# A change to a kernel

A Trainium2 kernel in raw Bass. Each change is traced through the code before it is run; then its result is given, and at the end why.

## The inputs

From the reference program:

~~~python
D_MODEL = 1024
BATCH = 1
SEQ = 256
DEPTH = 2
CHUNK = 64
Q_BLOCK = 128
MLA_HEADS = 8
MLA_NOPE = 64
MLA_ROPE = 32
MLA_V = 64
Q_LORA = 384
KV_LORA = 256
ROPE_THETA = 10000.0
SB_HEADS = 8
SB_DIM = 64
C_HEADS = 16
C_DIM = 64
LEFT_CHUNKS = 8
BAND = (LEFT_CHUNKS + 1) * CHUNK
REL_CLIP = 256
D_FF = -(-8 * D_MODEL // (3 * 256)) * 256
EVEN_IN = Q_LORA + KV_LORA + MLA_ROPE + 3 * SB_HEADS * SB_DIM
MIX_EVEN = MLA_HEADS * MLA_V + SB_HEADS * SB_DIM
MIX_ODD = C_HEADS * C_DIM
N_EVEN = (DEPTH + 1) // 2
N_ODD = DEPTH // 2
RMS_EPS = 1e-6
DEPTH_2 = 1
HEAD_DIM = 64
W_BR = D_MODEL // 2
N_BRANCH = 3
H_A = W_BR // HEAD_DIM
MOBA_BLOCK = 256
MOBA_TOPK = 3
MOBA_QCHUNK = 32
DIL_PAIRS = ((128, 1), (512, 4), (2048, 16))
N_DIL = len(DIL_PAIRS)
H_B = W_BR // HEAD_DIM
DIL_QCHUNK = 64
H_C = W_BR // HEAD_DIM
KV_C = 2
SWA_WINDOW = 128
N_BUCKETS = 32
REL_MAX_DIST = 2048
H_TOT = H_A + N_DIL * H_B + H_C
OFF_A = 0
OFF_B = H_A
OFF_C = H_A + N_DIL * H_B
EPS = 1e-6
def setup_inputs(seed=0):
    out = dict(first_inputs(seed))
    for name, value in second_inputs(seed + 1).items():
        if name != "x":
            out[name + "_2"] = value
    return out
def setup_inputs(seed=0):
    import zlib
    import numpy as np
    out = dict(_drawn_inputs(seed))
    spreads = {}
    factors = {'ev_g_cq': 8.0,
     'ev_g_ckv': 6.355,
     'od_rel_bias': 4.66,
     'ln_g_2': 8.0,
     'qk_g_2': 8.0,
     'sinks_2': 189.834,
     'rel_bias_2': 2.863}
    for name, (base, spread) in spreads.items():
        noise = np.random.default_rng([zlib.crc32(name.encode()), seed]).standard_normal(out[name].shape)
        drawn = base * np.exp(spread * noise) if base else spread * noise
        out[name] = __import__('jax').numpy.asarray(drawn.astype(out[name].dtype))
    for name, factor in factors.items():
        out[name] = (out[name] * factor).astype(out[name].dtype)
    return out
~~~

## The kernel

This version passes the check below. Parts that the changes do not touch are left out, as marked.

~~~python
import math
from contextlib import ExitStack
import numpy as np
import concourse.bass as bass
from concourse import mybir
P = 128
TB = 2
S = TB * P
D = 1024
KT = D // P
FF = 2816
FT = 256
NF = FF // FT
UNIT = 2048
RING = 3
HD = 64
MLA_QK = 96
BR = 512
REL = 383
MASKED = -1e30
# ... lines 21 to 32 left out
        self.unit = 0
        self.slot = 0
        self.chunk = 0
        self.pair = 0
        self.turn = 0
        self.bank = 0
        self.proj = 0
        self.written = 0
    def next_unit(self):
        self.unit = self.unit + 1
        self.slot = (self.slot + 1) % RING
def build_program(nc, x, w_in0, g_cq, w_uq, g_ckv, w_ukv, w_out0, w_qkv, rel_band, w_out1, g_mix, g_ffn,
# ... lines 45 to 50 left out
    with ctx:
        def sb(name, shape, dt=f32):
            return ctx.enter_context(nc.sbuf_tensor(name, shape, dt))
        def sem(name):
            return ctx.enter_context(nc.semaphore(name))
        h = sb("h", [P, TB, D])
        uT_hi = sb("uT_hi", [P, KT, S], f32r)
        uT_lo = sb("uT_lo", [P, KT, S], f32r)
        oT_hi = sb("oT_hi", [P, KT, S], f32r)
        oT_lo = sb("oT_lo", [P, KT, S], f32r)
        w_raw = sb("w_raw", [P, RING, UNIT])
        w_hi = sb("w_hi", [P, RING, UNIT], f32r)
        w_lo = sb("w_lo", [P, RING, UNIT], f32r)
        bias = sb("bias", [P, 4, 8, S])
        qkv = sb("qkv", [P, 3, TB, BR])
        qkT = sb("qkT", [P, 4, 512])
# ... lines 67 to 78 left out
        eps = sb("eps", [P, 1])
        stat = sb("stat", [P, 5, 16])
        negmax8 = sb("negmax8", [P, TB, 8])
# ... lines 82 to 88 stand in the diff
        flat_bias = bias[:, :, :, :].rearrange("p a b c -> p (a b c)")
        flat_heads = heads[:, :, :, :].rearrange("p a b c -> p (a b c)")
        flat_qkv = qkv[:, :, :, :].rearrange("p a b c -> p (a b c)")
# ... lines 92 to 117 left out
        acc = [ctx.enter_context(nc.psum_tensor(f"acc{i}", [P, 512], f32)) for i in range(4)]
        pair_ps = ctx.enter_context(nc.psum_tensor("pair_ps", [P, 2, 512], f32))
        turn_ps = ctx.enter_context(nc.psum_tensor("turn_ps", [P, 2, 512], f32))
        qkT_ps, out_ps = acc[2], acc[3]
# ... lines 122 to 138 left out
        lo_done = sem("lo_done")
        unit_used = sem("unit_used")
        blk0_done = sem("blk0_done")
        acc_read = sem("acc_read")
        turned = sem("turned")
# ... lines 144 to 148 left out
        dve_self = sem("dve_self")
# ... lines 150 to 154 left out
        qkT_done = sem("qkT_done")
        qkT_read = sem("qkT_read")
# ... lines 157 to 159 left out
        prob_done = sem("prob_done")
# ... lines 161 to 167 left out
        out_read = sem("out_read")
        proj_done = sem("proj_done")
# ... lines 170 to 177 left out
        band_ready = sem("band_ready")
# ... lines 179 to 182 left out
        def since(e, s, v):
            if isinstance(v, int) and v <= 0:
                return
            e.wait_ge(s, v)
        def key_cols(blk):
            return (slice(0, 128), slice(128, 256)) if blk == 0 else (slice(128, 384), slice(0, 256))
        def back(cols):
            return slice(S - cols.stop, S - cols.start)
        block = ctx.enter_context(nc.Block())
        @block.sync
        def _(sp):
# ... lines 194 to 196 left out
            def load(parts):
                since(sp, lo_done, n.unit - (RING - 1))
                for dst, src in parts:
                    sp.dma_start(dst, src).then_inc(raw_full[n.slot], 32 // len(parts))
                n.next_unit()
            def rows(w, kt0, nkt, cols):
                return w[kt0 * P:(kt0 + nkt) * P, cols].rearrange("(k p) c -> p k c", p=P)
            def view(nkt, width):
                return w_raw[:, n.slot, 0:nkt * width].rearrange("p (k c) -> p k c", k=nkt)
            def chunk_units(w, nkt, cols, width):
                for kt0 in range(0, nkt, 4):
                    m = min(4, nkt - kt0)
                    load([(view(m, width), rows(w, kt0, m, cols))])
# ... lines 210 to 217 left out
            def down_unit(layer, c):
                src = w_down[layer][bass.ds(c * FT, FT), :].rearrange("(k p) c -> p k c", p=P)
                load([(view(2, D), src)])
            def swiglu_units(layer):
# ... lines 222 to 225 left out
                with sp.Fori(2, NF) as c:
                    n.unit = u0 + (c - 2) * 3
                    step_units(layer, c)
                    down_unit(layer, c - 1)
# ... lines 230 to 243 stand in the diff
                chunk_units(w_uq, 3, slice(384 * i, 384 * i + 384), 384)
            for i in range(2):
                chunk_units(w_ukv, 2, slice(512 * i, 512 * i + 512), 512)
# ... lines 247 to 254 stand in the diff
                chunk_units(w_in2, KT, slice(512 * i, 512 * i + 512), 512)
            u0 = n.unit
            with sp.Fori(0, 3) as g:
# ... lines 258 to 266 left out
            for i in range(3):
                for half in range(2):
                    c0 = 8448 + D * i + 512 * half
# ... lines 270 to 277 left out
        def _(pool):
            pool.memset(eps[:, :], EPS).then_inc(eps_set, 1)
            pool.memset(ones, 1.0).then_inc(eps_set, 1)
            for dst, src in ((onehot[:, :], bucket_onehot), (dist_m, dist_mask),
# ... lines 282 to 284 left out
                pool.dma_start(dst, src).then_inc(consts, 16)
# ... lines 286 to 304 left out
        def _(pe):
# ... lines 306 to 308 left out
            def tokens(blk):
                return slice(blk * P, blk * P + P)
# ... lines 311 to 343 left out
            def proj_half(kts, blk, first, last, ahead=0):
# ... lines 345 to 356 left out
                if blk == 1:
                    done.then_inc(unit_used, 1)
                    n.next_unit()
            def proj_unit(kts, first, last):
                for blk in range(TB):
                    proj_half(kts, blk, first, last)
            def turn(tile, nkt, banks):
                for k in range(nkt):
                    for blk in range(TB):
                        c0 = (k % 2) * S + blk * P
                        done = transpose(banks[k // 2][:, c0:c0 + P], tile(k, blk), ident[:, :])
                    if k % 2 or k == nkt - 1:
                        done.then_inc(turned, 1)
                        n.bank = n.bank + 1
            def turn_stream(norm):
                for blk in range(TB):
# ... lines 373 to 376 left out
                    for kt in range(KT):
                        c0 = (kt % 2) * S + blk * P
                        done = transpose(stream_banks[norm][kt // 2][:, c0:c0 + P], h[:, blk, P * kt:P * kt + P], ident[:, :])
                        if blk == 1 and kt % 2:
                            done.then_inc(turned, 1)
# ... lines 382 to 384 left out
            def turn_pair(kind, t, banks=(0,)):
                qkT_ps = qk_banks[banks[t % len(banks)]]
                since(pe, qkT_read, n.turn - min(t, len(banks) - 1))
# ... lines 388 to 394 stand in the diff
            def turn_heads(tile, t, bank):
                for i in range(4):
                    done = transpose(bank[0:MLA_QK, P * i:P * i + P], tile[:, i % 2, 2 * t + i // 2, :], ident[:, :])
                done.then_inc(qkT_done, 1)
                n.turn = n.turn + 1
            def logits(kind, t, pair0, turn0):
                pe.wait_ge(qkT_read, turn0 + (t + 1))
                since(pe, logit_read, pair0 + t)
                for j in range(2):
# ... lines 404 to 410 stand in the diff
            def turn_probs(kind, t, pair0):
                if kind == "mla" or kind == "band":
# ... lines 413 to 422 left out
            def values(kind, t, pair0):
                pe.wait_ge(prT_act, pair0 + (t + 1))
# ... lines 425 to 431 stand in the diff
                    if kind != "last":
                        o = out_ps[HD * j:HD * j + HD, 0:S]
                        mm(o[:, 0:128], v0, pr[:, 0:128], start=True, stop=True)
# ... lines 435 to 442 left out
            def attention_step(kind, s, pair0, turn0, lag=1):
                if s < 4:
                    logits(kind, s, pair0, turn0)
                if lag <= s < 4 + lag:
                    turn_probs(kind, s - lag, pair0)
                if lag < s:
                    values(kind, s - lag - 1, pair0)
# ... lines 450 to 472 stand in the diff
            def project_and_attend(widths, kind, qk, copied):
                pair0, turn0 = n.pair, n.turn
                s = 0
                for width in widths:
                    for k0 in (0, 4):
                        def between(blk, s=s):
# ... lines 479 to 486 left out
                        if s == 1:
                            turn_pair(kind, 3)
                        if s < 5:
# ... lines 490 to 504 stand in the diff
                    mm(acc[2][0:40, 0:REL], tabT[:, :], onehot[:, :], start=True, stop=True).then_inc(tab_done, 1)
                def stick_turns(t0, copied):
                    def run():
                        pe.wait_ge(acc_read, copied)
                        if t0 == 0:
                            pe.wait_ge(rel_ready, 1)
                        else:
                            pe.wait_ge(turned_lo, n.bank)
                        for j in range(2):
                            turn_tokens(t0 + j, side_banks[j])
# ... lines 515 to 517 left out
                def sb_probs(t):
                    return lambda: turn_probs("sb", t, 0)
                def sb_values(t):
                    def run():
                        pe.wait_ge(acc_read, 10)
                        values("sb", t, 0)
                    return run
                def turn_cq():
                    pe.wait_ge(acc_read, 4)
                    pe.wait_ge(qkT_read, 2)
                    turn(lambda k, blk: cq[:, blk, P * k:P * k + P], 3, side_banks)
                def turn_ckv():
                    pe.wait_ge(acc_read, 8)
                    pe.wait_ge(qkT_read, 3)
                    turn(lambda k, blk: ckv[:, blk, P * k:P * k + P], 2, side_banks)
                def turn_queries(t):
                    def run():
                        if t < 2:
                            pe.wait_ge(qk_ready, 1)
                            pe.wait_ge(logit_read, 4)
                        turn_mla(q_mla, t, t)
                    return run
                def turn_keys(t):
                    pe.wait_ge(acc_read, 16 if t < 2 else 18)
                    turn_mla(k_mla, t, 4 + t)
                def turn_mla(tile, t, i):
                    before = {3: 1, 4: 2, 5: 3, 6: 6, 7: 7}
# ... lines 545 to 563 stand in the diff
                chunk_of(512, (sb_logits(1),), none, (turn_cq,), (sb_probs(0),))
# ... lines 565 to 575 stand in the diff
                turn_keys(0)
                pe.wait_ge(acc_read, 18)
                pe.wait_ge(out_read, 2)
# ... lines 579 to 581 left out
                pe.wait_ge(out_read, 4)
# ... lines 583 to 586 left out
                pe.wait_ge(qkT_read, 12)
# ... lines 588 to 596 left out
                pe.wait_ge(out_read, 6)
# ... lines 598 to 602 left out
                pe.wait_ge(out_read, 8)
                out_piece(0, 1, (1,), first=True).then_inc(unit_used, 1)
                out_piece(1, 1, (1,)).then_inc(unit_used, 1)
                out_piece(2, 1).then_inc(unit_used, 1)
# ... lines 607 to 610 left out
            def swiglu():
                n0, b0 = n.written, n.bank
                def step_unit(c, k0):
# ... lines 614 to 621 left out
                    done.then_inc(unit_used, 1)
# ... lines 623 to 630 left out
                def step(c, first):
                    step_unit(c, 0)
                    turn_hidden(c - 1)
                    step_unit(c, 4)
                    down(c - 1, first, False)
# ... lines 636 to 648 left out
            transpose(acc[3][0:32, 64:104], tab, ident[0:40, 0:40]).then_inc(tables_T, 1)
            turn_stream(MIX0)
            first_mixer()
# ... lines 652 to 662 stand in the diff
            project((512, 512, 512))
            u0, c0, p0, t0 = n.unit, n.chunk, n.pair, n.turn
# ... lines 665 to 672 left out
            for i in range(3):
# ... lines 674 to 677 left out
                for half in range(2):
                    if i or half:
                        chunk(uT_hi, uT_lo, KT, 512)
                    pe.wait_ge(turned_lo, n.bank)
# ... lines 682 to 685 left out
            pe.wait_ge(acc_read, n.chunk * 2)
            pe.wait_ge(turned_lo, n.bank)
# ... lines 688 to 691 left out
            pe.wait_ge(turned_lo, n.bank)
# ... lines 693 to 695 left out
        def _(act):
# ... lines 697 to 715 left out
            def link(ins):
                own[0] = own[0] + 1
                ins.then_inc(act_self, 1)
                act.wait_ge(act_self, own[0])
# ... lines 720 to 726 left out
            def slot_step(width=UNIT, ahead_exists=True):
                if ahead_exists:
                    round_unit(2, width)
                n.next_unit()
                n.raw_local += 1
# ... lines 732 to 774 left out
            def scale_of(blk, sign=1):
                i = 5 if sign > 0 else 6
                return norms[:, n.norm, i, blk:blk + 1]
            def copy_block(blk, copies):
                if blk == 0:
                    act.wait_ge(blk0_done, n.chunk + 1)
                else:
                    act.wait_ge(unit_used, n.unit)
                for i, (dst, src, func, scale) in enumerate(copies):
                    done = activation(dst, src, func, scale=scale)
                done.then_inc(acc_read, 1)
# ... lines 786 to 791 left out
            def copy_pair(kind, t, pair0, banks=(0,)):
                qkT_ps = qk_banks[banks[t % len(banks)]]
                act.wait_ge(qkT_done, n.turn + 1)
                if kind == "last":
                    activation(qkT[:, t, 0:S], qkT_ps[:, 0:S], ACT.Copy, scale=g_now[:, 0:1])
                    activation(qkT[:, t, S:2 * S], qkT_ps[:, S:2 * S], ACT.Copy,
                               scale=g_now[:, 1:2]).then_inc(qkT_read, 1)
                else:
                    activation(qkT[:, t, :], qkT_ps[:, :], ACT.Copy).then_inc(qkT_read, 1)
# ... lines 801 to 808 left out
            def exponentiate(kind, t, pair0, head0):
                act.wait_ge(max_done, pair0 + (t + 1) - 4)
                pr = logit[:, t % 3, :, :]
# ... lines 812 to 818 stand in the diff
            def copy_probs(t, pair0):
                act.wait_ge(prT_done, pair0 + (t + 1))
                activation(prT[:, t % 2, 0, :], turn_ps[:, 0, 0:384], ACT.Copy).then_inc(prT_act, 1)
            def round_outputs(t, pair0, kt0):
                act.wait_ge(out_done, pair0 + (t + 1))
                activation(oT_hi[:, kt0 + t, :], out_ps[:, 0:S], ACT.Copy).then_inc(out_hi, 1)
            def attention_step(kind, s, pair0, head0, kt0=None):
                if kt0 is not None and 3 <= s:
                    round_outputs(s - 3, pair0, kt0)
                if 1 <= s < 5:
# ... lines 829 to 849 stand in the diff
                for done in chunks:
                    for _ in range(2):
# ... lines 852 to 857 left out
            def project_and_attend(chunks, kind, head0=0, gains=None, prefetch=(UNIT,) * 6, after={}, kt0=None):
# ... lines 859 to 862 left out
                for s in range(6):
# ... lines 864 to 871 left out
                    if s == 1:
                        copy_pair(kind, 3, pair0)
                    if s % 2 and s < 2 * len(chunks) - 1:
# ... lines 875 to 904 stand in the diff
                                         acc[blk][:, 0:384], ACT.Copy, scale_of(blk))])
                    return run
                def ukv_copy(i):
                    def run(blk):
                        src = acc[blk][:, :].rearrange("p (n c) -> p n c", c=128)
                        copy_part(blk, [(k_mla[:, blk, 4 * i:4 * i + 4, 0:HD], src[:, :, 0:HD], ACT.Copy, scale_of(blk)),
# ... lines 911 to 920 stand in the diff
                    for blk in range(TB):
                        activation(square_flat[:, 0:width], tile[:, blk, 0:width], ACT.Square, scale=width ** -0.5,
                                   accum_out=norms[:, norm, 0, blk:blk + 1]).then_inc(squared, 1)
                        n.squares += 1
                        act.wait_ge(squared, n.squares)
# ... lines 926 to 932 stand in the diff
                for t in range(2):
                    turned_copy(qkT[:, t, :], side_banks[t])
# ... lines 935 to 938 left out
                slot_step(1152)
                mean_squares(CQ, cq, 384)
# ... lines 941 to 947 stand in the diff
                slot_step()
                copy_probs(1, 0)
# ... lines 950 to 966 left out
                copy = uq_copy(0)
# ... lines 968 to 972 left out
                copy = uq_copy(1)
# ... lines 974 to 1010 left out
            def copy_qkv(i):
                def done():
                    if i < 2:
                        since(act, qkT_done, n.turn)
                    else:
                        since(act, out_done, n.used)
                    copy_chunk(plain(lambda blk: qkv[:, i, blk, :]))
                return done
# ... lines 1019 to 1061 left out
                def step(c):
                    slot_step()
                    split_hidden(c - 1)
                    slot_step()
                    gate(c)
                    slot_step()
# ... lines 1068 to 1088 left out
            activation(gain_T[:, :], acc[3][:, 0:GAIN_ROWS], ACT.Copy).then_inc(gains_set, 1)
            activation(tabT[:, :], acc[3][0:32, 64:104], ACT.Copy).then_inc(gains_set, 1)
# ... lines 1091 to 1099 left out
            first_mixer()
            stream_norm(FFN0)
            scaled_by(FFN0)
# ... lines 1103 to 1113 stand in the diff
            act.wait_ge(gains_merged, 1)
            stream_norm(FINAL, LN2)
            for blk in range(TB):
# ... lines 1117 to 1122 left out
            u0, c0, p0, t0, local0, base0 = n.unit, n.chunk, n.pair, n.turn, n.raw_local, n.raw_base
            own0, s0, q0, r0 = own[0], n.sums, n.squares, n.roots
# ... lines 1125 to 1134 left out
            def sigmoid():
                act.wait_ge(acc_read, n.chunk * 2)
# ... lines 1137 to 1149 left out
                def run():
                    act.wait_ge(comb_d, i + 1)
                    activation(comb[:, lo:hi, :, :], comb[:, lo:hi, :, :], ACT.Exp).then_inc(comb_a, 1)
# ... lines 1153 to 1181 left out
        def _(dve):
# ... lines 1183 to 1186 left out
            def link(ins):
                own[0] = own[0] + 1
                ins.then_inc(dve_self, 1)
                dve.wait_ge(dve_self, own[0])
# ... lines 1191 to 1195 left out
            def slot_step(width=UNIT, ahead_exists=True):
                if ahead_exists:
                    split_unit(2, width)
                n.next_unit()
# ... lines 1200 to 1241 left out
            def add_projection():
                n.proj += 1
                for blk in range(TB):
                    if blk == 0:
                        dve.wait_ge(proj_done, n.proj)
                    else:
                        dve.wait_ge(unit_used, n.unit)
# ... lines 1249 to 1253 left out
            def maxima(kind, t, pair0, head0, bias_of):
                pr = logit[:, t % 3, :, :]
# ... lines 1256 to 1258 left out
                for blk in range(TB):
                    cols, mask_cols = key_cols(blk)
                    done = v.scalar_tensor_tensor(pr[:, :, cols][:, :, ::-1], pair_ps[:, :, cols][:, :, ::-1], scale,
                                                  bias_of(t, mask_cols), ALU.mult, ALU.add)
# ... lines 1263 to 1269 stand in the diff
                pr = logit[:, t % 3, :, :]
                dve.wait_ge(logit_done, t + 1)
                since(dve, prT_done, t - 2)
                for blk in range(TB):
                    cols, mask_cols = key_cols(blk)
# ... lines 1275 to 1278 left out
            def stick_left(t):
                dve.wait_ge(keep_done, t + 1)
                for blk in range(TB):
                    cols = key_cols(blk)[0]
# ... lines 1283 to 1287 left out
            def stick_weights(t):
                pr = logit[:, t % 3, :, :]
                v.tensor_tensor(pr, pr, sticks[t % 2], ALU.mult).then_inc(prob_done, 1)
            def copy_probs(t, pair0):
                dve.wait_ge(prT_done, pair0 + (t + 1))
# ... lines 1293 to 1303 stand in the diff
                v.tensor_tensor(oT_lo[:, kt0 + t, :], out_ps[:, 0:S],
                                oT_hi[:, kt0 + t, :].bitcast(f32), ALU.subtract).then_inc(out_read, 1)
            def token_outputs(t, pair0, head0):
                dve.wait_ge(out_done, pair0 + (t + 1))
                o = out_ps[:, 0:S].rearrange("p (b n d) -> p b n d", b=TB, n=2)
                v.tensor_scalar_mul(heads[:, :, bass.ds(head0 + 2 * t, 2), :], o, 1.0).then_inc(out_read, 1)
                if t == 3:
# ... lines 1311 to 1338 stand in the diff
                for s in range(6):
                    slot_step(prefetch[s])
                    if s in after_unit:
                        after_unit[s]()
                    if s in done:
                        done[s]()
            def project_and_attend(units, kind, head0=0, bias_of=None, done={}, prefetch=(UNIT,) * 6, after_unit={}):
                for s in range(6):
                    if s < units:
                        slot_step(prefetch[s])
                    if s in after_unit:
                        after_unit[s]()
# ... lines 1351 to 1358 stand in the diff
                dve.wait_ge(squared, n.squares)
                n.sums = n.sums + 1
                v.tensor_reduce(stat[:, 0, :], square[:, :, :].rearrange("p b (n d) -> p (b n) d", d=HD),
                                op=ALU.add, axis=AX.X).then_inc(summed, 1)
            def head_norm(i):
                def run():
                    dve.wait_ge(summed, n.sums)
                    sharpen(stat[:, 0, :], stat[:, 1, :], stat[:, 2, :], stat[:, 3, :], HD)
                    q = qkv[:, i, :, :].rearrange("p b (n d) -> p (b n) d", d=HD)
                    v.tensor_tensor(q, q, stat[:, 2, :].unsqueeze(2).broadcast_to([P, 16, HD]), ALU.mult)\
                        .then_inc(qk_ready, 1)
                    n.qk = n.qk + 1
                    dve.wait_ge(qk_ready, n.qk)
# ... lines 1372 to 1477 left out
                def step(c):
                    slot_step()
                    split_hidden(c - 1)
                    slot_step()
                    gate(c)
                    slot_step()
# ... lines 1484 to 1503 left out
            split_unit(1)
            first_mixer()
# ... lines 1506 to 1517 stand in the diff
            split_banks(uT_hi, uT_lo, 0, KT, stream_banks[LN2], LN2)
            n.squares = n.squares + 2
# ... lines 1520 to 1529 left out
            u0, p0, own0, s0, q0, r0, k0 = n.unit, n.pair, own[0], n.sums, n.squares, n.roots, n.qk
# ... lines 1531 to 1540 left out
            def swish_gate(i):
                n.exps += 1
                dve.wait_ge(gate_exp, n.exps)
# ... lines 1544 to 1640 left out
    chunk = np.where(j // 64 <= (P + p) // 64, 0.0, MASKED).astype(f)
# ... lines 1642 to 1662 left out
    first = {"w_in0": "ev_w_in", "g_cq": "ev_g_cq", "w_uq": "ev_w_uq", "g_ckv": "ev_g_ckv", "w_ukv": "ev_w_ukv",
             "w_out0": "ev_w_out", "w_qkv": "od_w_qkv", "rel_band": "od_rel_bias", "w_out1": "od_w_out",
             "g_ln2": "ln_g_2", "w_in2": "w_in_2", "qk_g": "qk_g_2", "sinks": "sinks_2", "w_branch": "w_branch_2",
             "w_out2": "w_out_2"}
# ... lines 1667 to 1678 left out
~~~

## The check

Each version is built for the chip and then run in the instruction-level simulator with its race detector on. The run must end, and the outputs must be finite and agree with the reference within bounds. A version can fail by a data race, a semaphore race, a deadlock, NaN or inf, wrong values, a read of memory that it has not written, or a refusal by the build. The simulator fills memory that was never written with NaN and refuses most reads of bytes that still belong to an earlier tile. The race detector takes semaphore waits and drains, with what follows from them, as order. Queue order serves between TensorE's matmuls and transposes, except in the row-tile case below; on another engine it does not order a compute instruction's write after an earlier compute instruction's read, whatever the distance. It also counts as data races, when nothing orders them, two engines on one PSUM bank and 32-partition quadrant, reads included; two matmuls from different row tiles of one tiling mode into one bank and quadrant; and two Pool instructions in which different Q7 cores both read or both write the same 16 partitions, the cores being counted from each operand's start partition. A wait on an engine's compute instruction covers its earlier compute instructions. Most reads of SBUF or PSUM bytes last written under another tensor's name are refused, padding included.

## Change 1, to the kernel above

~~~diff
--- before.py
+++ after.py
@@ -82,7 +82,7 @@
         total8 = sb("total8", [P, TB, 8])
         negmax = sb("negmax", [P, TB, 40])
         total = sb("total", [P, TB, 40])
-        rtotal = sb("rtotal", [P, TB, 2])
+        rtotal = sb("rtotal", [P, 2, TB, 2])
         comb = sb("comb", [P, 8, TB, 8])
         cs = comb[:, :, :, :].rearrange("p a b c -> p (a b c)").rearrange("p (b i c) -> p b i c", b=TB, i=2)
         tabT = sb("tabT", [32, 40])
@@ -230,14 +230,14 @@
                 n.unit = u0 + 3 * (NF - 2)
                 down_unit(layer, NF - 1)
             sp.wait_ge(tables, TABLES)
-            def stick_units(half):
+            def head_units(w, q0, k_off, half):
                 for kt0 in (0, 4):
                     v = view(4, 512)
                     load([(v[:, :, 256 * i:256 * i + 256],
-                           rows(w_in0, kt0, 4, bass.ds(672 + 512 * i + 256 * half, 256))) for i in range(2)])
-            stick_units(0)
+                           rows(w, kt0, 4, bass.ds(q0 + k_off * i + 256 * half, 256))) for i in range(2)])
+            head_units(w_in0, 672, 512, 0)
             chunk_units(w_in0, KT, slice(0, 384), 384)
-            stick_units(1)
+            head_units(w_in0, 672, 512, 1)
             chunk_units(w_in0, KT, slice(384, 672), 288)
             chunk_units(w_in0, KT, slice(1696, 2208), 512)
             for i in range(2):
@@ -247,8 +247,9 @@
             proj_units(w_out0, (4, 6, 0, 2))
             swiglu_units(0)
             for g in range(2):
-                for i in range(3):
-                    chunk_units(w_qkv, KT, slice(1024 * i + 512 * g, 1024 * i + 512 * g + 512), 512)
+                for half in (2 * g, 2 * g + 1):
+                    head_units(w_qkv, 0, D, half)
+                chunk_units(w_qkv, KT, slice(2 * D + 512 * g, 2 * D + 512 * g + 512), 512)
             proj_units(w_out1)
             swiglu_units(1)
             for i in range(3):
@@ -388,7 +389,7 @@
                 turn_tokens(t, qkT_ps)
             def turn_tokens(t, bank):
                 for i in range(4):
-                    src = qkv[:, i // 2, i % 2, P * t:P * t + P]
+                    src = qkv[:, i // 2, i % 2, P * (t % 4):P * (t % 4) + P]
                     done = transpose(bank[:, P * i:P * i + P], src, ident[:, :])
                 done.then_inc(qkT_done, 1)
                 n.turn = n.turn + 1
@@ -404,7 +405,7 @@
                     if kind == "mla":
                         q, k = [tile[0:MLA_QK, t, S * j:S * j + S] for tile in (qkT, kT_mla)]
                     else:
-                        q, k = [qkT[HD * j:HD * j + HD, t, S * i:S * i + S] for i in range(2)]
+                        q, k = [qkT[HD * j:HD * j + HD, t % 4, S * i:S * i + S] for i in range(2)]
                     mm(pair_ps[:, j, 0:128], q[:, 0:128], k[:, 0:128], start=True, stop=True)
                     done = mm(pair_ps[:, j, 128:384], q[:, 128:256], k, start=True, stop=True)
                 done.then_inc(logit_done, 1)
@@ -425,7 +426,7 @@
                 pe.wait_ge(prT_dve, pair0 + (t + 1))
                 since(pe, out_read, pair0 + t)
                 for j in range(2):
-                    c0 = P * t + HD * j
+                    c0 = P * (t % 4) + HD * j
                     v0, v1 = [(v_mla[:, blk, c0:c0 + HD] if kind == "mla" else qkv[:, 2, blk, c0:c0 + HD])
                               for blk in range(TB)]
                     pr = prT[:, t % 2, j, :]
@@ -450,23 +451,6 @@
             def group_ready(qk, copied):
                 pe.wait_ge(qk_ready, qk)
                 pe.wait_ge(acc_read, copied)
-            def attend(kind, order):
-                pair0, turn0 = n.pair, n.turn
-                for s in range(7):
-                    if s < 2:
-                        turn_pair(kind, 2 * s, (0, 1, 2))
-                        turn_pair(kind, 2 * s + 1, (0, 1, 2))
-                    attention_step(kind, s, pair0, turn0, lag=2)
-                    if s == 3:
-                        proj_half((order[0], order[0] + 1), 0, True, False)
-                    if s == 5:
-                        proj_half((order[1], order[1] + 1), 0, False, False, ahead=1)
-                n.pair = pair0 + 4
-                pe.wait_ge(out_read, n.pair)
-                for i, k0 in enumerate(order[0:2]):
-                    proj_half((k0, k0 + 1), 1, i == 0, False)
-                for i, k0 in enumerate(order[2:4]):
-                    proj_unit((k0, k0 + 1), False, i == 1)
             def project(widths):
                 for width in widths:
                     chunk(uT_hi, uT_lo, KT, width)
@@ -490,15 +474,79 @@
                             attention_step(kind, s, pair0, turn0)
                         s += 1
                 n.pair = pair0 + 4
+            def halves(x_hi, x_lo, kts, width, first, last, between):
+                def run(blk):
+                    for step in between[blk]:
+                        step()
+                chunk_unit(x_hi, x_lo, kts, width, first, last, run)
+            def chunk_of(width, *between):
+                for i, k0 in enumerate((0, 4)):
+                    halves(uT_hi, uT_lo, range(k0, k0 + 4), width, k0 == 0, k0 == 4, between[2 * i:2 * i + 2])
+            def output_piece(kt0, i, blk, halves=(0, 1), first=False, last=False):
+                slot = (n.slot + i) % RING
+                if blk == 0:
+                    pe.wait_ge(lo_done, n.unit + (i + 1))
+                wh, wl = [w[:, slot, :].rearrange("p (k c) -> p k c", k=2) for w in (w_hi, w_lo)]
+                for k, kt in enumerate((kt0, kt0 + 1)):
+                    xh, xl = oT_hi[:, kt, tokens(blk)], oT_lo[:, kt, tokens(blk)]
+                    for j, (xp, wp) in enumerate(((xh, wh), (xh, wl), (xl, wh))):
+                        for half in halves:
+                            done = mm(acc[2 * blk + half][:, :], xp, wp[:, k, 512 * half:512 * half + 512],
+                                      start=first and k == 0 and j == 0, stop=last and k == 1 and j == 2)
+                return done
+            def band_mixer():
+                pair0, turn0, copied = n.pair, n.turn, 2 * n.chunk
+                def turned(t, after):
+                    def run():
+                        pe.wait_ge(acc_read, copied + after)
+                        since(pe, qkT_read, turn0 + t)
+                        turn_tokens(t, qkT_ps[:, :])
+                    return run
+                def logs(t):
+                    return lambda: logits("band", t, pair0, turn0)
+                def probs(t):
+                    return lambda: turn_probs("band", t, pair0)
+                def vals(t):
+                    def run():
+                        pe.wait_ge(acc_read, copied + (6 if t < 4 else 12))
+                        values("band", t, pair0)
+                    return run
+                none = ()
+                chunk_of(512, none, none, none, none)
+                chunk_of(512, none, (turned(0, 2),), (turned(1, 2),), (logs(0),))
+                chunk_of(512, (logs(1),), (turned(2, 4),), (turned(3, 4), probs(0)), (logs(2),))
+                chunk_of(512, (logs(3), probs(1)), (vals(0),), (probs(2), vals(1)), (probs(3), vals(2)))
+                chunk_of(512, none, (turned(4, 8), vals(3)), (turned(5, 8),), (logs(4),))
+                chunk_of(512, (logs(5),), (turned(6, 10),), (turned(7, 10), probs(4)), (logs(6),))
+                logs(7)()
+                probs(5)()
+                pe.wait_ge(out_read, pair0 + 4)
+                pe.wait_ge(qkT_read, turn0 + 8)
+                pe.wait_ge(lo_done, n.unit + 1)
+                output_piece(0, 0, 1, (0,), first=True)
+                pe.wait_ge(acc_read, copied + 12)
+                output_piece(0, 0, 0, first=True)
+                vals(4)()
+                probs(6)()
+                output_piece(2, 1, 0)
+                vals(5)()
+                probs(7)()
+                output_piece(2, 1, 1, (0,))
+                vals(6)()
+                pe.wait_ge(out_read, pair0 + 6)
+                output_piece(4, 2, 0)
+                vals(7)()
+                n.pair = pair0 + 8
+                output_piece(4, 2, 1, (0,))
+                pe.wait_ge(out_read, n.pair)
+                output_piece(0, 0, 1, (1,), first=True).then_inc(unit_used, 1)
+                output_piece(2, 1, 1, (1,)).then_inc(unit_used, 1)
+                output_piece(4, 2, 1, (1,)).then_inc(unit_used, 1)
+                output_piece(6, 3, 0, last=True).then_inc(proj_done, 1)
+                output_piece(6, 3, 1, last=True).then_inc(unit_used, 1)
+                for _ in range(4):
+                    n.next_unit()
             def first_mixer():
-                def halves(x_hi, x_lo, k0, kts, width, first, last, between):
-                    def run(blk):
-                        for step in between[blk]:
-                            step()
-                    chunk_unit(x_hi, x_lo, kts, width, first, last, run)
-                def chunk_of(width, *between):
-                    for i, k0 in enumerate((0, 4)):
-                        halves(uT_hi, uT_lo, k0, range(k0, k0 + 4), width, k0 == 0, k0 == 4, between[2 * i:2 * i + 2])
                 def distances():
                     pe.wait_ge(consts, CONSTS)
                     pe.wait_ge(gains_set, 2)
@@ -545,19 +593,9 @@
                     if i in before:
                         pe.wait_ge(qkT_read, 4 + before[i])
                     turn_heads(tile, t, mla_banks[i])
+                order = (4, 6, 0, 2)
                 def out_piece(i, blk, halves=(0, 1), first=False, last=False):
-                    slot = (n.slot + i) % RING
-                    if blk == 0:
-                        pe.wait_ge(lo_done, n.unit + (i + 1))
-                    wh, wl = [w[:, slot, :].rearrange("p (k c) -> p k c", k=2) for w in (w_hi, w_lo)]
-                    for k, kt in enumerate((order[i], order[i] + 1)):
-                        xh, xl = oT_hi[:, kt, tokens(blk)], oT_lo[:, kt, tokens(blk)]
-                        for j, (xp, wp) in enumerate(((xh, wh), (xh, wl), (xl, wh))):
-                            for half in halves:
-                                done = mm(acc[2 * blk + half][:, :], xp, wp[:, k, 512 * half:512 * half + 512],
-                                          start=first and k == 0 and j == 0, stop=last and k == 1 and j == 2)
-                    return done
-                order = (4, 6, 0, 2)
+                    return output_piece(order[i], i, blk, halves, first, last)
                 none = ()
                 chunk_of(512, none, none, (distances,), none)
                 chunk_of(384, none, (stick_turns(0, 2),), (sb_logits(0),), none)
@@ -565,11 +603,11 @@
                 chunk_of(288, (sb_probs(1),), (stick_turns(2, 6),), none, (sb_logits(2),))
                 chunk_of(512, none, (sb_logits(3),), (turn_ckv,), none)
                 pe.wait_ge(turned_lo, n.bank - 1)
-                halves(oT_hi, oT_lo, 0, range(3), 384, True, True, (none, (sb_values(0),)))
-                halves(oT_hi, oT_lo, 0, range(3), 384, True, True, ((sb_probs(2),), (sb_values(1),)))
+                halves(oT_hi, oT_lo, range(3), 384, True, True, (none, (sb_values(0),)))
+                halves(oT_hi, oT_lo, range(3), 384, True, True, ((sb_probs(2),), (sb_values(1),)))
                 pe.wait_ge(turned_lo, n.bank)
-                halves(uT_hi, uT_lo, 0, range(2), 512, True, True, (none, (sb_probs(3), sb_values(2))))
-                halves(uT_hi, uT_lo, 0, range(2), 512, True, True,
+                halves(uT_hi, uT_lo, range(2), 512, True, True, (none, (sb_probs(3), sb_values(2))))
+                halves(uT_hi, uT_lo, range(2), 512, True, True,
                        (none, (turn_queries(0), turn_queries(1), sb_values(3))))
                 turn_queries(2)()
                 turn_queries(3)()
@@ -652,11 +690,7 @@
             turn_stream(FFN0)
             swiglu()
             turn_stream(MIX1)
-            project((512, 512, 512))
-            project_and_attend((512, 512, 512), "band", 1, 24)
-            group_ready(1, 30)
-            pe.wait_ge(out_read, n.pair)
-            attend("band", (0, 2, 4, 6))
+            band_mixer()
             turn_stream(FFN1)
             swiglu()
             turn_stream(LN2)
@@ -812,7 +846,7 @@
                 for blk in range(TB):
                     cols = key_cols(blk)[0]
                     for j in range(2):
-                        head = slice(2 * t + j, 2 * t + j + 1)
+                        head = slice(2 * (t % 4) + j, 2 * (t % 4) + j + 1)
                         done = activation(pr[:, j, cols], pr[:, j, cols], ACT.Exp,
                                           bias=negmax8[:, blk, head], accum_out=total8[:, blk, head])
                 done.then_inc(prob_done, 1)
@@ -829,21 +863,6 @@
                     exponentiate(kind, s - 1, pair0, head0)
                 if 2 <= s:
                     copy_probs(s - 2, pair0)
-            def attend(kind, kt0, head0=0):
-                pair0 = n.pair
-                for s in range(8):
-                    if s < 2:
-                        copy_pair(kind, 2 * s, pair0, (0, 1, 2))
-                        copy_pair(kind, 2 * s + 1, pair0, (0, 1, 2))
-                    if 3 < s:
-                        round_outputs(s - 4, pair0, kt0)
-                    if 2 <= s < 6:
-                        copy_probs(s - 2, pair0)
-                    if s < 4:
-                        exponentiate(kind, s, pair0, head0)
-                n.pair = pair0 + 4
-                for _ in range(4):
-                    slot_step()
             def project(chunks, prefetch=(UNIT,) * 6):
                 s = 0
                 later = None
@@ -875,30 +894,106 @@
                         later = chunks[s // 2]()
                     if s in after:
                         after[s]()
-                if kind == "band":
-                    round_outputs(3, pair0, kt0)
                 later = chunks[-1]()
                 if later:
                     later()
                 n.pair = pair0 + 4
+            def copy_part(blk, copies):
+                copy_block(blk, copies)
+                if blk == 1:
+                    n.chunk = n.chunk + 1
+            def heads_copy(half):
+                def run(blk):
+                    dst = qkv[:, 0:2, blk, 256 * half:256 * half + 256]
+                    copy_part(blk, [(dst, acc[blk][:, :].rearrange("p (i c) -> p i c", i=2), ACT.Copy,
+                                     scale_of(blk))])
+                return run
+            def v_copy(blk):
+                copy_part(blk, [(qkv[:, 2, blk, :], acc[blk][:, :], ACT.Copy, scale_of(blk))])
+            def turned_copy(dst, bank):
+                act.wait_ge(qkT_done, n.turn + 1)
+                activation(dst, bank[0:dst.shape[0], :], ACT.Copy).then_inc(qkT_read, 1)
+                n.turn = n.turn + 1
+            def band_mixer():
+                pair0 = n.pair
+                def turned(t):
+                    turned_copy(qkT[:, t % 4, :], qkT_ps[:, :])
+                def exps(t):
+                    exponentiate("band", t, pair0, 0)
+                def probs(t):
+                    copy_probs(t, pair0)
+                def outs(t):
+                    round_outputs(t, pair0, 0)
+                slot_step()
+                slot_step()
+                copy = heads_copy(0)
+                copy(0)
+                copy(1)
+                slot_step()
+                turned(0)
+                slot_step()
+                turned(1)
+                copy = heads_copy(1)
+                copy(0)
+                copy(1)
+                exps(0)
+                slot_step()
+                turned(2)
+                exps(1)
+                slot_step()
+                turned(3)
+                probs(0)
+                v_copy(0)
+                exps(2)
+                v_copy(1)
+                slot_step()
+                probs(1)
+                outs(0)
+                exps(3)
+                slot_step()
+                probs(2)
+                outs(1)
+                copy = heads_copy(0)
+                copy(0)
+                probs(3)
+                outs(2)
+                copy(1)
+                slot_step()
+                turned(4)
+                outs(3)
+                slot_step()
+                turned(5)
+                copy = heads_copy(1)
+                copy(0)
+                copy(1)
+                exps(4)
+                slot_step()
+                turned(6)
+                exps(5)
+                slot_step()
+                turned(7)
+                probs(4)
+                v_copy(0)
+                exps(6)
+                v_copy(1)
+                probs(5)
+                slot_step()
+                exps(7)
+                outs(4)
+                probs(6)
+                outs(5)
+                probs(7)
+                outs(6)
+                outs(7)
+                n.pair = pair0 + 8
+                for _ in range(3):
+                    slot_step()
             def first_mixer():
-                def copy_part(blk, copies):
-                    copy_block(blk, copies)
-                    if blk == 1:
-                        n.chunk = n.chunk + 1
-                def stick_copy(half):
-                    def run(blk):
-                        dst = qkv[:, 0:2, blk, 256 * half:256 * half + 256]
-                        copy_part(blk, [(dst, acc[blk][:, :].rearrange("p (i c) -> p i c", i=2), ACT.Copy,
-                                         scale_of(blk))])
-                    return run
                 def cq_copy(blk):
                     copy_part(blk, [(cq[:, blk, :], acc[blk][:, 0:384], ACT.Copy, scale_of(blk))])
                 def ckv_copy(blk):
                     copy_part(blk, [(ckv[:, blk, :], acc[blk][:, 0:256], ACT.Copy, scale_of(blk)),
                                     (k_rot[:, blk, :], acc[blk][:, 256:288], ACT.Copy, scale_of(blk))])
-                def v_copy(blk):
-                    copy_part(blk, [(qkv[:, 2, blk, :], acc[blk][:, :], ACT.Copy, scale_of(blk))])
                 def uq_copy(i):
                     def run(blk):
                         copy_part(blk, [(q_mla[:, blk, 4 * i:4 * i + 4, :].rearrange("p n c -> p (n c)"),
@@ -911,10 +1006,6 @@
                                         (v_mla[:, blk, 256 * i:256 * i + 256].rearrange("p (n c) -> p n c", c=HD),
                                          src[:, :, HD:128], ACT.Copy, scale_of(blk))])
                     return run
-                def turned_copy(dst, bank):
-                    act.wait_ge(qkT_done, n.turn + 1)
-                    activation(dst, bank[0:dst.shape[0], :], ACT.Copy).then_inc(qkT_read, 1)
-                    n.turn = n.turn + 1
                 def mla_copy(i):
                     turned_copy((qkT, kT_mla)[i // 4][0:MLA_QK, i % 4, :], mla_banks[i])
                 def mean_squares(norm, tile, width):
@@ -926,7 +1017,7 @@
                 scaled_by(MIX0)
                 slot_step(1536)
                 slot_step(1536)
-                copy = stick_copy(0)
+                copy = heads_copy(0)
                 copy(0)
                 copy(1)
                 slot_step()
@@ -941,7 +1032,7 @@
                 keep_odds(1)
                 slot_step(1152)
                 split_banks(oT_hi, 0, 3, side_banks, CQ)
-                copy = stick_copy(1)
+                copy = heads_copy(1)
                 copy(0)
                 copy_probs(0, 0)
                 copy(1)
@@ -1103,11 +1194,7 @@
             swiglu()
             stream_norm(MIX1)
             scaled_by(MIX1)
-            n.used = 8
-            project([copy_qkv(i) for i in range(3)])
-            n.used = 12
-            project_and_attend([copy_qkv(i) for i in range(3)], "band", 0, kt0=0)
-            attend("band", 4, 8)
+            band_mixer()
             stream_norm(FFN1)
             scaled_by(FFN1)
             swiglu()
@@ -1263,7 +1350,7 @@
                 done.then_inc(logit_read, 1)
                 dve.wait_ge(logit_read, pair0 + (t + 1))
                 for blk in range(TB):
-                    done = v.tensor_reduce(negmax8[:, blk, 2 * t:2 * t + 2], pr[:, :, key_cols(blk)[0]],
+                    done = v.tensor_reduce(negmax8[:, blk, 2 * (t % 4):2 * (t % 4) + 2], pr[:, :, key_cols(blk)[0]],
                                            op=ALU.max, axis=AX.X, negate=True)
                 done.then_inc(max_done, 1)
             def stick_odds(t):
@@ -1293,11 +1380,11 @@
                 v.tensor_copy(prT[:, t % 2, 1, :], turn_ps[:, 1, 0:384]).then_inc(prT_dve, 1)
             def normalise(t, pair0):
                 dve.wait_ge(prob_done, pair0 + (t + 1))
-                link(v.reciprocal(rtotal[:, :, :], total8[:, :, 2 * t:2 * t + 2]))
+                link(v.reciprocal(rtotal[:, t % 2, :, :], total8[:, :, 2 * (t % 4):2 * (t % 4) + 2]))
                 for blk in range(TB):
                     for j in range(2):
                         pr = logit[:, t % 3, j, key_cols(blk)[0]]
-                        done = v.tensor_scalar_mul(pr, pr, rtotal[:, blk, j:j + 1])
+                        done = v.tensor_scalar_mul(pr, pr, rtotal[:, t % 2, blk, j:j + 1])
                 done.then_inc(normed, 1)
             def outputs(t, pair0, kt0):
                 dve.wait_ge(out_hi, pair0 + (t + 1))
@@ -1311,28 +1398,70 @@
                     v.tensor_copy(negmax[:, :, bass.ds(head0, 8)], negmax8[:, :, :])
                     v.tensor_copy(total[:, :, bass.ds(head0, 8)], total8[:, :, :])
             def attention_step(kind, s, pair0, head0, bias_of):
-                if kind != "last" and 3 <= s:
-                    outputs(s - 3, pair0, head0)
-                if kind == "band" and 1 <= s < 5:
-                    normalise(s - 1, pair0)
                 if s < 4:
                     maxima(kind, s, pair0, head0, bias_of)
                 if 1 <= s < 5:
                     copy_probs(s - 1, pair0)
                 if kind == "last" and 2 <= s:
                     token_outputs(s - 2, pair0, head0)
-            def attend(kind, kt0, bias_of):
-                for s in range(8):
-                    if 1 <= s < 5:
-                        normalise(s - 1, n.pair)
-                    if 3 < s:
-                        outputs(s - 4, n.pair, kt0)
-                    if s < 4:
-                        maxima(kind, s, n.pair, None, bias_of)
-                    if 2 <= s < 6:
-                        copy_probs(s - 2, n.pair)
-                n.pair = n.pair + 4
+            def band_mixer():
+                pair0 = n.pair
+                def table(t, cols):
+                    return bias[:, 2 + t // 4, 2 * (t % 4):2 * (t % 4) + 2, back(cols)]
+                def tops(t):
+                    maxima("band", t, pair0, None, table)
+                def norm(t):
+                    normalise(t, pair0)
+                def probs(t):
+                    copy_probs(t, pair0)
+                def outs(t):
+                    outputs(t, pair0, 0)
                 for _ in range(4):
+                    slot_step()
+                dve.wait_ge(band_ready, 1)
+                tops(0)
+                tops(1)
+                norm(0)
+                slot_step()
+                norm(1)
+                probs(0)
+                slot_step()
+                tops(2)
+                tops(3)
+                probs(1)
+                norm(2)
+                slot_step()
+                norm(3)
+                outs(0)
+                probs(2)
+                slot_step()
+                outs(1)
+                probs(3)
+                outs(2)
+                slot_step()
+                outs(3)
+                slot_step()
+                tops(4)
+                slot_step()
+                tops(5)
+                norm(4)
+                norm(5)
+                probs(4)
+                slot_step()
+                tops(6)
+                tops(7)
+                probs(5)
+                norm(6)
+                slot_step()
+                norm(7)
+                outs(4)
+                probs(6)
+                outs(5)
+                probs(7)
+                outs(6)
+                outs(7)
+                n.pair = pair0 + 8
+                for _ in range(3):
                     slot_step()
                 add_projection()
             def project(done, prefetch=(UNIT,) * 6, after_unit={}):
@@ -1351,8 +1480,6 @@
                     attention_step(kind, s, n.pair, head0, bias_of)
                     if s in done:
                         done[s]()
-                if kind == "band":
-                    outputs(3, n.pair, head0)
                 n.pair = n.pair + 4
             def head_sums():
                 n.squares = n.squares + 1
@@ -1506,12 +1633,9 @@
             stream_norm(FFN0)
             swiglu(FFN0)
             stream_norm(MIX1)
-            project({})
-            dve.wait_ge(band_ready, 1)
+            band_mixer()
             def table(slot):
                 return lambda t, cols: bias[:, slot, 2 * t:2 * t + 2, back(cols)]
-            project_and_attend(6, "band", 0, table(2))
-            attend("band", 4, table(3))
             stream_norm(FFN1)
             swiglu(FFN1)
             dve.wait_ge(gains_merged, 1)
~~~

### Trace

1. Hunks in order.
- `rtotal` grows from [P,TB,2] to [P,2,TB,2] (16 more bytes per partition).
- Sync: `stick_units` becomes `head_units(w, q0, k_off, half)`; `w_qkv` now loads as heads 0, heads 1, v, heads 2, heads 3, v.
- PE: `t % 4` in `turn_tokens`, `logits` and `values`. `attend` removed. `halves`, `chunk_of` and `output_piece` lifted out, `band_mixer` added (acc[0..3], turn_ps, pair_ps, qkT_done, logit_done, out_done, unit_used, proj_done). `k0` dropped from `halves`.
- ACT: `t % 4` in `exponentiate`; `attend` and the band tail removed; copy helpers lifted; `band_mixer` added; `n.used = 8/12` gone.
- DVE: `t % 4` for negmax8/total8, `t % 2` for rtotal; band parts removed from `attention_step`; `band_mixer` added.

2. Weight columns. `head_units(w_qkv, 0, D, half)` takes q at 256*half and k at 1024+256*half. Halves 2 and 3 give q 512..1023 and k 1536..2047; v comes from 2048+512g. ACT `heads_copy(half)` with half 0 or 1 puts them in qkv columns 0:256 or 256:512. Pair t=4 reads columns 0:128, heads 8 and 9; its bias is `bias[:, 2 + t // 4, 2 * (t % 4)...]`, slot 3 rows 0:2, the old `table(3)`. Each `head_units` load has two parts of 16 increments, total 32. Agreement holds.

3. Unit counts. Sync: 12 + 4 = 16. ACT `slot_step`: 2, then before turned 0, 1, 2, 3, before probs(1), probs(2), turned 4, 5, 6, 7, exps(7), then 3: 2+4+2+4+1+3 = 16. DVE: 4, then before norm(1), tops(2), norm(3), outs(1), outs(3), tops(4), tops(5), tops(6), norm(7), then 3: 16. PE: 12 in chunks, 4 `next_unit`; unit_used gets 12+3+1 = 16. The body of `split_unit` is left out; `split_unit(2, width)` with RING 3 means step k fills unit k+2 and needs unit k-1 used.

4. Does the first half deadlock? Let U1.. be the units.
- PE U3 blk 1 `turned(0, 2)` needs acc_read copied+2: ACT copies after step 2, whose `unit_used` wait is U2. U4: turned(1), then logs(0) needs qkT_read turn0+1, met.
- ACT heads_copy(1) waits U4. U5: logs(1) needs logit_read pair0+1, from tops(0), which DVE runs after step 4. U5 and U6 need DVE steps 3 and 4, both earlier.
- U6: turned(3), probs(0) needs norm(0), which follows tops(1) and exps(0); logs(2) needs turned(2), after ACT step 5.
- ACT exps(2) needs tops(2), after DVE step 6 and logs(2). v_copy(1) follows, so U7 blk 1 can open.
- U7: logs(3) needs tops(2). probs(1), vals(0). DVE then runs tops(3), probs(1), norm(2); ACT step 7, probs(1), outs(0), exps(3), step 8.
- U8: probs(2), vals(1) needs out_read pair0+1 from outs(0), after DVE step 7 and norm(3). probs(3) needs norm(3); vals(2) needs outs(1), after DVE step 8. ACT copy(1) waits U8, and its probs(3)/outs(2) come from PE's U8. No cycle.

5. Second half. U9 blk 1: turned(4, 8) needs heads_copy blk 1, met; vals(3) needs outs(2), which precedes DVE step 9. U10: turned(5), logs(4). U11: logs(5) needs tops(4), after step 10; U12 needs step 10, met. U12: turned(7), probs(4) needs norm(4), after tops(5); logs(6) needs tops(5). Then logs(7) needs tops(6), after step 12 (U11 used). probs(5) needs norm(5), which waits exps(5), before ACT step 12. Closed.

6. Projection tail, n.unit = u0+12. Piece 0 needs U13 (DVE step 11), piece 1 U14 (step 12), piece 2 U15 (step 13, needing U12 used). DVE step 13 precedes norm(7), but step 13 needs only ACT step 13, placed before exps(7). Piece 3 needs U16, step 14, needing U13 used: `output_piece(0, 0, 1, (1,), first=True).then_inc(unit_used, 1)` precedes it. vals(5), (6), (7) need outs(4), (5), (6); these alternate with probs(6), (7) in the same order on ACT and DVE. probs(7) on PE comes after vals(5), needing probs(6) reads: both engines do these after outs(4), available from vals(4). No cycle.

7. Do projection banks collide? acc[2] is `qkT_ps`: the first piece (blk 1, half 0) follows `qkT_read, turn0 + 8`, so ACT has read it. acc[3] is `out_ps`: half (1,) of blk 1 waits until out_read reaches pair0+8, and outs(7) follows ACT's own read through out_hi. acc[0] and acc[1] open after acc_read copied+12. Each bank is begun once with first=True and closed once by the last piece. Bytes of oT: kt 0..3 after out_read pair0+4, kt 4,5 after +6, kt 6,7 after +8.

8. Is qkv overwritten early? heads_copy(0) of group two is after ACT's waits on turned(0..3). v_copy(0) of group two writes qkv[:,2] after outs(3), whose out_done comes from vals(3), the last reader of old v. New v readers wait copied+12. Fine.

9. rtotal write after read on DVE is not ordered by the queue in this check. norm(2) reuses norm(0)'s slot: probs(0) lies between, waiting prT_done from a PE transpose that depends on normed (that wait is in omitted lines of `turn_probs`). norm(3): probs(1). norm(4) and norm(5), adjacent, use slots 0 and 1, with probs(2) and probs(3) earlier. norm(6): probs(4); norm(7): probs(5). The second slot is what makes norm(4), norm(5) adjacent legal. The reciprocal's result is read after `link`, which supplies a semaphore wait, one of the things that the Trainium skill's Vector page names as removing the stale read in a same-engine read-after-write.

10. Other rings. logit slot t%3: tops(3) after DVE probs(0); tops(5) after probs(2); tops(6) after probs(3); tops(7), slot 1 last used by t=4, after probs(4). prT slot t%2: PE issues probs(t) after vals(t-2) for every t, and prT_done covers the earlier matmuls. negmax8: tops(4..7) follow norm(0..3), each of which waited prob_done. total8: exps(4) waits tops(4), after norm(0). qkT slot 0: turned(4) is behind logs(0) on PE.

11. Counters. pair0 = 8: max_done waits 8+t+1-4 = 5+t, following four MLA maxima, linear through t=7. Turn +8, chunk +6 and pair +8 match the removed code. Old constants 24 and 30 equal 18+6 and 18+12 with copied = 18.

12. Removed `n.used` settings: `copy_qkv` still reads it for i=2. Who sets it for the last mixer lies in omitted lines (1125 to 1134 among them), so this cannot be decided here. The removed qk_ready wait concerned value 1, already met in `turn_queries`. `attend` has no printed caller left. `stick_copy` was replaced at both printed uses; `order` is defined before `out_piece` is called.

13. Weighing: no fault found. The riskiest new accesses are the early projection into acc[2], closed by `pe.wait_ge(qkT_read, turn0 + 8)`, and adjacent norm(4)/norm(5), closed by `rtotal[:, t % 2, ...]` with probs(2), probs(3) before. The remaining doubt is the omitted setting of `n.used`. The forecast is that the version passes.

Verdict before the run: it passes the check (chance of passing: 87 in 100).

### Result

The version passed the check. It also gave the right result on a Trainium2 chip.

## Why change 1 passed

A near version failed with a data race:

~~~text
RaceCondition: Single-core race (core 0)
WRITE(rtotal) without proper synchronization with prior op READ(rtotal) which is DVE instruction #265, but this WRITE is only synchronized with DVE instructions through #264.
Prior Instruction I-5719 : DVE TensorScalarPtr wait:S[dve_self]>=41 out=[dt.float32@logit_set:[[2304, 128], [1, 128]]] in=[dt.float32@logit_set:[[2304, 128], [1, 128]], dt.float32@rtotal_set:[[4, 128], [1, 1]]] op0=AluOpType.mult reverse0=False op1=AluOpType.bypass reverse1=False apply_transpose=False is_tensor_scalar_addr=False is_scalar_tensor_tensor=False is_tensor_tensor_scan=False negate_second_output=False 
[cut]
~~~

From that version to this one:

~~~diff
--- before.py
+++ after.py
@@ -83,5 +83,5 @@
         negmax = sb("negmax", [P, TB, 40])
         total = sb("total", [P, TB, 40])
-        rtotal = sb("rtotal", [P, TB, 2])
+        rtotal = sb("rtotal", [P, 2, TB, 2])
         comb = sb("comb", [P, 8, TB, 8])
         cs = comb[:, :, :, :].rearrange("p a b c -> p (a b c)").rearrange("p (b i c) -> p b i c", b=TB, i=2)
@@ -1381,9 +1381,9 @@
             def normalise(t, pair0):
                 dve.wait_ge(prob_done, pair0 + (t + 1))
-                link(v.reciprocal(rtotal[:, :, :], total8[:, :, 2 * (t % 4):2 * (t % 4) + 2]))
+                link(v.reciprocal(rtotal[:, t % 2, :, :], total8[:, :, 2 * (t % 4):2 * (t % 4) + 2]))
                 for blk in range(TB):
                     for j in range(2):
                         pr = logit[:, t % 3, j, key_cols(blk)[0]]
-                        done = v.tensor_scalar_mul(pr, pr, rtotal[:, blk, j:j + 1])
+                        done = v.tensor_scalar_mul(pr, pr, rtotal[:, t % 2, blk, j:j + 1])
                 done.then_inc(normed, 1)
             def outputs(t, pair0, kt0):
~~~

The easiest break was `rtotal`. In the old `attend`, `maxima` of pair t came after `normalise` of pair t-1. The `prob_done` wait of `normalise(t)` came from an ACT exponential that had waited for that `maxima`, so it covered the earlier reads.

The new DVE order loses this. `tops(1)` precedes `norm(0)`, `tops(3)` precedes `norm(2)`, `tops(5)` precedes `norm(4)` and `tops(7)` precedes `norm(6)`. In each case the next norm's `prob_done` wait covers nothing later than its own `tops`.

With one `rtotal`, the near version's reciprocal wrote over values that a `TensorScalarPtr` (#265) still counted as reading. DVE was ordered only through #264, which is likely the reciprocal behind `link`. The pair is not named. It is likely one of (0,1), (2,3), (4,5) or (6,7), and the printed lines show no covering wait for any of them.

`rtotal[:, t % 2, :, :]` moves the reuse to norm(t-2). Between the two, DVE has run `probs(t-2)`, whose `prT_done` wait follows the PE transposes of the normalised probabilities. This holds for t = 2 to 7. The rule, that queue order does not cover a write after an earlier read on this engine, is the check's and the message's.

The trace in hindsight. The forecast was right. Step 9 decided it: it found the write after read on `rtotal` and listed the `probs` call that covers each slot's reuse. It singled out norm(4)/norm(5); the pairs (0,1), (2,3) and (6,7) show no covering wait in the printed lines either (a `slot_step()`, which calls `split_unit` with its unprinted body, stands between them), and the two slots take the reuse away from them too.

The unit counts of 16, the wait 5+t on `max_done` and the constants 24 and 30 recount correctly.

Steps 3 to 6 rested on the unprinted body of `split_unit`, and step 9 on the omitted wait on `normed` in `turn_probs`. The doubt over `n.used` in step 12 is settled by the pass for the checked run.

To carry over. When a software pipeline on VectorE is reordered, check for each small scratch tile that the wait before its next write comes from work issued after its last read. If the maxima now run ahead of the normalisation, the old semaphore chain no longer covers that read.
